# A change to a kernel

A Trainium2 kernel in raw Bass. Each change is traced through the code before it is run; then its result is given, and at the end why.

## The inputs

From the reference program:

~~~python
D_MODEL = 1024
BATCH = 1
SEQ = 256
DEPTH = 2
N_MIXERS = 2
N_RET_LAYERS = (DEPTH + 1) // 2
N_CONV_LAYERS = DEPTH // 2
RET_HEADS = D_MODEL // 256
RET_QK_DIM = D_MODEL // RET_HEADS
RET_V_DIM = 2 * D_MODEL // RET_HEADS
RET_CHUNK = 128
ROPE_BASE = 10000.0
CONV_WIDTH = 31
FF_DIM = 7 * D_MODEL // 2
N_EXPERTS = 8
TOP_K = 2
EPS = 1e-6
kernel_name = "hybrid_retention_conformer_moe"
_drawn_inputs = setup_inputs
def setup_inputs(seed: int = 0) -> dict:
    key = jax.random.key(seed)
    ks = jax.random.split(key, 20)
    f32 = jnp.float32
    D, F, E = D_MODEL, FF_DIM, N_EXPERTS
    ret_in = 2 * RET_HEADS * RET_QK_DIM + 2 * RET_HEADS * RET_V_DIM
    ret_v = RET_HEADS * RET_V_DIM
    def nrm(k, shape, fan_in):
        return jax.random.normal(k, shape, f32) * (fan_in ** -0.5)
    def gain(k, shape):
        return 1.0 + 0.02 * jax.random.normal(k, shape, f32)
    def bias(k, shape):
        return 0.02 * jax.random.normal(k, shape, f32)
    return {
        "x": jax.random.normal(ks[0], (BATCH, SEQ, D), f32),
        "positions": jnp.broadcast_to(jnp.arange(SEQ, dtype=jnp.int32)[None, :], (BATCH, SEQ)),
        "norm_mix_g": gain(ks[1], (DEPTH, D)),
        "norm_ffn_g": gain(ks[2], (DEPTH, D)),
        "final_norm_g": gain(ks[3], (D,)),
        "ret_w_in": nrm(ks[4], (N_RET_LAYERS, D, ret_in), D),
        "ret_w_out": nrm(ks[5], (N_RET_LAYERS, ret_v, D), ret_v),
        "conv_w_pw1": nrm(ks[6], (N_CONV_LAYERS, D, 2 * D), D),
        "conv_b_pw1": bias(ks[7], (N_CONV_LAYERS, 2 * D)),
        "conv_w_dw": nrm(ks[8], (N_CONV_LAYERS, CONV_WIDTH, D), CONV_WIDTH),
        "conv_b_dw": bias(ks[9], (N_CONV_LAYERS, D)),
        "conv_ln_g": gain(ks[10], (N_CONV_LAYERS, D)),
        "conv_ln_b": bias(ks[11], (N_CONV_LAYERS, D)),
        "conv_w_pw2": nrm(ks[12], (N_CONV_LAYERS, D, D), D),
        "conv_b_pw2": bias(ks[13], (N_CONV_LAYERS, D)),
        "ffn_w_gu": nrm(ks[14], (N_RET_LAYERS, D, 2 * F), D),
        "ffn_w_down": nrm(ks[15], (N_RET_LAYERS, F, D), F),
        "moe_w_router": nrm(ks[16], (N_CONV_LAYERS, D, E), D),
        "moe_w_gu": nrm(ks[17], (N_CONV_LAYERS, E, D, 2 * F), D),
        "moe_w_down": nrm(ks[18], (N_CONV_LAYERS, E, F, D), F),
    }
def setup_inputs(seed=0):
    import zlib
    import numpy as np
    out = dict(_drawn_inputs(seed))
    spreads = {}
    factors = {'final_norm_g': 9.07,
     'conv_b_pw1': 3.942,
     'conv_ln_g': 2.844,
     'conv_ln_b': 6.661,
     'conv_b_pw2': 4.827}
    for name, (base, spread) in spreads.items():
        noise = np.random.default_rng([zlib.crc32(name.encode()), seed]).standard_normal(out[name].shape)
        drawn = base * np.exp(spread * noise) if base else spread * noise
        out[name] = __import__('jax').numpy.asarray(drawn.astype(out[name].dtype))
    for name, factor in factors.items():
        out[name] = (out[name] * factor).astype(out[name].dtype)
    return out
~~~

## The kernel

This version passes the check below. Parts that the changes do not touch are left out, as marked.

~~~python
import numpy as np
import concourse.bass as bass
from concourse import mybir
from contextlib import ExitStack
SEQ, D, P = 256, 1024, 128
TILES = SEQ // P
HEADS, DQK, DV = 4, 256, 512
FF, NE = 3584, 8
TAPS = 31
EPS = 1e-6
BANK = 512
DC = D // P
RAW, SPLIT = 6, 3
BLK = 2048
# ... lines 15 to 19 left out
B_PW2 = B_PW1 + 8
# ... lines 21 to 26 left out
HALF = P // 2
VECTOR_CHUNKS = 4
GROUPS = 2 * (DC - VECTOR_CHUNKS)
EARLY_GROUPS = 5
SHIFTS = (TAPS + 1) // 2
QUARTER = D // 4
# ... lines 33 to 37 left out
def trunk(nc, x, positions, norm_mix_g, norm_ffn_g, final_norm_g, ret_w_in, ret_w_out, conv_w_pw1,
# ... lines 39 to 43 left out
    with ctx:
        ctx.enter_context(nc.allow_non_contiguous_dma(reason="small vectors"))
        cursor = [(nc.sbuf_base + 63) // 64 * 64]
        def at(name, shape, dt, where=None):
            size = int(np.prod(shape[1:])) * 4
            off = cursor[0] if where is None else where
            if where is None:
                cursor[0] += (size + 63) // 64 * 64
            assert off + size <= nc.sbuf_usable_end, (name, off + size)
            return nc.alloc_sbuf_tensor_at(name, shape, dt, offset=off)
        raw = [at(f"raw{i}", [P, BLK], f32) for i in range(RAW)]
        whi = [at(f"whi{i}", [P, BLK], f32r) for i in range(SPLIT)]
        wlo = [at(f"wlo{i}", [P, BLK], f32r) for i in range(SPLIT)]
        res = at("res", [P, TILES, D], f32)
        z_at = cursor[0]
        z = at("z", [P, TILES, D], f32)
# ... lines 60 to 63 left out
        gains = at("gains", [P, 2, D], f32)
        mats = at("mats", [P, 6, P], f32)
        ident, earlier, ones, iota, fold, share = (mats[:, i, :] for i in range(6))
# ... lines 67 to 69 left out
        wdwT = at("wdwT", [P, TAPS * DC], f32)
        ss = at("ss", [P, 2], f32)
        group_bias = at("group_bias", [P, GROUPS], f32, cursor[0] - 32)
# ... lines 73 to 75 left out
        lnv = at("lnv", [P, 2, 2], f32)
        mhalf = at("mhalf", [P, 8], f32)
        stage_at = cursor[0]
        o_at = stage_at
        gain_rows = at("gain_rows", [DC, P], f32, o_at)
        gain_cols = at("gain_cols", [P, DC], f32, o_at + 512)
        qk = at("qk", [P, 2, TILES, D], f32, o_at)
# ... lines 83 to 95 left out
        S = at("S", [P, 2, 384], f32, r_at + 8192)
# ... lines 97 to 103 left out
        hT = at("hT", [P, 4, TILES, 2 * P], f32r, stage_at)
        hTh, hTl, hTmix = hT[:, :, :, 0:P], hT[:, :, :, P:2 * P], hT[:, :, :, HALF:HALF + P]
        sgate = at("sgate", [P, TILES, BANK], f32, stage_at + 8192)
        hid = at("hid", [P, TILES, BANK], f32, stage_at + 12288)
# ... lines 108 to 112 left out
        conv_at = stage_at + 16384
        sig_tiles = [at("sig0", [P, 2, SEQ], f32, stage_at + 8192),
# ... lines 115 to 117 left out
        unread = at("unread", [P, TILES, D], f32, conv_at + 16384)
        unread3 = at("unread3", [P, TILES, D], f32, conv_at)
        uT = at("uT", [P, VECTOR_CHUNKS, PAD + SEQ], f32, stage_at + 10240)
        most_phases = at("most_phases", [P, GROUPS - 1, PHASE], f32, gains_at)
        last_phases = at("last_phases", [P, PHASE], f32, stage_at + 14816)
        phases = [most_phases[:, g, :] for g in range(GROUPS - 1)] + [last_phases[:, :]]
        group_taps = at("group_taps", [P, GROUPS, TAPS + 1], f32, conv_at + 46208)
        group_mats = [at(f"group_mats{g}", [P, SHIFTS * P], f32, where) for g, where in enumerate(
# ... lines 126 to 131 stand in the diff
        yh = at("yh", [P, 2, D], f32r, m_at)
        yl = at("yl", [P, 2, D], f32r, m_at + 8192)
        spare = [at("spare0", [P, BLK], f32, m_at), at("spare1", [P, BLK], f32, conv_at + 8192),
                 at("spare2", [P, BLK], f32, m_at + 8192), at("spare3", [P, BLK], f32, conv_at + 16384)]
        ring = raw + spare
        onehot = at("onehot", [P, TILES, 2 * P], f32r, m_at + 16384)
# ... lines 138 to 153 left out
        zeros = at("zeros", [P, BANK], f32r, m_at + 24000)
        z_rows = nc.dram_tensor("z_rows", (SEQ + 1, D), f32, kind="Internal").ap()
        table = nc.dram_tensor("slot_table", (2 * NE * P, 1), f32, kind="Internal").ap()
        by_slot = table.rearrange("(p n) o -> p (n o)", p=P)
        xg = at("xg", [P, 4, D], f32, conv_at)
# ... lines 159 to 163 left out
        both = at("both", [P, TILES], f32, m_at + 21760)
# ... lines 165 to 170 left out
        last_yh = at("last_yh", [P, D], f32r, conv_at + 8192)
        last_yl = at("last_yl", [P, D], f32r, conv_at + 12288)
        xb0 = at("xb0", [P, DC, 2 * P], f32r, conv_at + 16384)
        xb1 = at("xb1", [P, DC, 2 * P], f32r, z_at)
        acc = at("acc", [P, D], f32, m_at + 12288)
# ... lines 176 to 180 left out
        bank = [ctx.enter_context(nc.psum_tensor(f"bank{i}", [P, BANK], f32)) for i in range(8)]
        def sem(name):
            return ctx.enter_context(nc.semaphore(name))
        arrived = [sem(f"arrived{i}") for i in range(RAW)]
        spare_in = [sem(f"spare_in{i}") for i in range(len(spare))]
        hi_done = sem("hi_done")
        lo_done = sem("lo_done")
        pe_done = sem("pe_done")
# ... lines 189 to 231 left out
        u_done = sem("u_done")
# ... lines 233 to 235 left out
        tap_done = sem("tap_done")
        tap_seq = sem("tap_seq")
        y_pe = sem("y_pe")
        pad_set = sem("pad_set")
        y_done = sem("y_done")
        mu_ps = sem("mu_ps")
        yc_done = sem("yc_done")
        sq_done = sem("sq_done")
# ... lines 244 to 250 stand in the diff
        vl_done = sem("vl_done")
        identr_done = sem("identr_done")
        hT32_done = sem("hT32_done")
        hT32b_done = sem("hT32b_done")
        lg_ps = sem("lg_ps")
        lg_max = sem("lg_max")
# ... lines 257 to 260 left out
        moe_set = sem("moe_set")
# ... lines 262 to 321 left out
        idle = wlo[SPLIT - 1][:, 0:BANK]
# ... lines 323 to 335 left out
        def home(block, six=0):
            turn_of = block - B_MOE
            if not isinstance(six, int) or not 0 <= turn_of < MOE_BLOCKS:
                return block % RAW
            return FIRST_RING[turn_of % (len(ring) if turn_of < MOE_BLOCKS - RAW else MOE_BLOCKS - RAW)]
        def user_before(block):
            return max((b for b in range(block) if home(b) == home(block)), default=-1)
        def landings(block, six=0):
            place = home(block, six)
            split_in_two = sum(home(b) == place for b in range(B_PW1, min(B_PW2, block + 1)))
            if isinstance(six, int) and block < B_MOE + MOE_BLOCKS:
                return sum(home(b) == place for b in range(block + 1)) + split_in_two
            count = block // RAW + 1 + split_in_two
            if block >= B_MOE:
                first = range(B_MOE, B_MOE + MOE_BLOCKS)
                count += sum(home(b) == place for b in first) - sum(b % RAW == place for b in first)
# ... lines 352 to 357 left out
        def absolute(block, six):
            return (block + 6 * six, 0) if isinstance(six, int) else (block, six)
# ... lines 360 to 374 left out
        def _(sp):
# ... lines 376 to 378 left out
            def load(base, src, six=0):
# ... lines 380 to 382 left out
                if before >= 0:
                    sp.wait_ge(lo_done, before + 1 + 6 * six)
                elif place == RAW:
                    sp.wait_ge(lnb_ps, 1)
                elif place == RAW + 2:
                    sp.wait_ge(lo_done, B_MOE + 1)
# ... lines 389 to 425 left out
            for b in range(8):
                q, half = b // 2, b % 2
                sp.wait_ge(lo_done, B_PW1 + b - RAW + 1)
# ... lines 429 to 496 left out
        def _(pool):
            nc.gpsimd.memset(idle[:, :].bitcast(f32), 0.0).then_inc(idle_set, 1)
            nc.gpsimd.memset(ident, 0.0).then_inc(ident_set, 1)
# ... lines 500 to 520 left out
            nc.gpsimd.memset(zeros[:, :].bitcast(f32), 0.0).then_inc(moe_set, 1)
            nc.gpsimd.memset(onehotT[:, :, :].bitcast(f32), 0.0).then_inc(moe_set, 1)
            nc.gpsimd.memset(comb[:, :, 0:1], 0.0).then_inc(moe_set, 1)
# ... lines 524 to 527 left out
            nc.gpsimd.memset(plan[:, 0:2, 0:1], 0).then_inc(moe_set, 1)
            pool.wait_ge(var_sb, 1)
            nc.gpsimd.tensor_tensor(lnv[:, 1, :], lnv[:, 0, :], mhalf[:, 0:2], ALU.pow).then_inc(lnr_done, 1)
# ... lines 531 to 539 left out
            def own(ins):
                seq[0] += 1
                ins.then_inc(pool_seq, 1)
# ... lines 543 to 545 left out
            nc.gpsimd.dma_start(z_rows[SEQ:SEQ + 1, :].rearrange("o (a n) -> (o a) n", a=2),
                                zeros[0:2, :].bitcast(f32)).then_inc(table_set, 16)
# ... lines 548 to 616 left out
        def _(act):
            seq = [0]
            def own(ins):
                seq[0] += 1
                ins.then_inc(act_seq, 1)
# ... lines 622 to 643 left out
            def hi(base, six=0):
# ... lines 645 to 647 left out
                if base >= SPLIT:
                    act.wait_ge(whi_read, base - SPLIT + 1 + 6 * six)
                    act.wait_ge(lo_done, base - SPLIT + 1 + 6 * six)
                nc.scalar.activation(whi[base % SPLIT][:, :], ring[place][:, :], ACT.Copy).then_inc(hi_done, 1)
# ... lines 652 to 672 left out
            def vg(n):
# ... lines 674 to 678 left out
                for t in range(TILES):
                    dst = (v if n < 8 else sg)[:, n % 4, t, :]
                    last = nc.scalar.activation(dst, bank[2 * (n % 3) + t][:, :], ACT.Copy if n < 8 else ACT.Silu,
                                                scale=rstd[:, t:t + 1])
# ... lines 683 to 702 left out
            def gate(h):
                for t in range(TILES):
                    act.wait_ge(o_free, 2 * h + t + 1)
                    act.wait_ge(gr_rstd, h + 1)
                    nc.scalar.activation(o[:, h, t, :], o[:, h, t, :], ACT.Copy,
                                         scale=gr[:, 1, 2 * h + t:2 * h + t + 1]).then_inc(gated, 1)
# ... lines 709 to 736 left out
            def silu(s, before, tiles, scaled=False):
# ... lines 738 to 740 left out
                for t in range(tiles):
                    if scaled:
                        act.wait_ge(rstd_done, 4)
                        last = nc.scalar.activation(sgate[:, t, :], bank[t][:, :], ACT.Silu, scale=rstd[:, t:t + 1])
# ... lines 745 to 800 left out
            def group_mat(g, shares=(0, TAPS + 1)):
                for j in range(*shares):
                    last = nc.scalar.activation(group_mats[g][:, j * HALF:(j + 1) * HALF], fold[:, 0:HALF], ACT.Copy,
                                                scale=group_taps[:, g, j:j + 1])
                if shares[1] == TAPS + 1:
                    last.then_inc(late_mats, 1)
            def split_phases(c):
                act.wait_ge(u_done, c + 1)
                act.wait_ge(pad_set, GROUPS + 1)
                for h in range(2):
                    g = 2 * (c - VECTOR_CHUNKS) + h
                    for r in range(2):
                        last = nc.scalar.activation(phases[g][r * HALF:(r + 1) * HALF, PAD // 2:PHASE],
# ... lines 814 to 822 stand in the diff
                                                    bank[c][lanes, h * P:(h + 1) * P], ACT.Identity,
                                                    bias=group_bias[lanes, g:g + 1])
                last.then_inc(y_pe, 1)
            hi(B_PW1 + 2)
            hi(B_PW1 + 3)
            hi(B_PW1 + 4)
            gate_sigmoid(0)
            act.wait_ge(early_mats, EARLY_GROUPS)
            group_mat(5, (0, 8))
            hi(B_PW1 + 5)
# ... lines 833 to 837 left out
            group_mat(5, (24, TAPS + 1))
            gate_sigmoid(2)
            hi(B_PW2)
# ... lines 841 to 849 left out
            hi(B_PW2 + 1)
            tap_out(5)
            hi(B_PW2 + 2)
            tap_out(6)
            tap_out(7)
            act.dma_start(gains[:, 0, :], final_norm_g.partition_broadcast(P)).then_inc(L["gain4"], 16)
            nc.scalar.activation(warm[:, 0:1], smallT[:, 0:1], ACT.Silu)
# ... lines 857 to 865 stand in the diff
                                         scale=smallT[:, DC + c:DC + c + 1]))
                nc.scalar.activation(xh[:, c, :, :], y[:, c, :].rearrange("p (t n) -> p t n", t=TILES), ACT.Copy).then_inc(vh_done, 1)
            hi(B_PW2 + 3)
            hi(B_MOE)
            hi(B_MOE + 1)
            def hT32_evac(t, q):
# ... lines 872 to 883 left out
            for t in range(TILES):
                act.wait_ge(z_done, 12 + 2 * t + 2)
                act.wait_ge(rstd_done, 6 + t + 1)
                nc.scalar.activation(z[:, t, :], z[:, t, :], ACT.Copy, scale=rstd[:, t:t + 1]).then_inc(zn_done, 1)
            nc.scalar.activation(identr[:, :], ident, ACT.Copy).then_inc(identr_done, 1)
# ... lines 889 to 1100 left out
            def part_full(e, part, tiles):
# ... lines 1102 to 1105 left out
                if part == PARTS - 1:
# ... lines 1107 to 1112 left out
            def solo_body(e, need):
                if isinstance(e, int):
                    for part in range(PARTS):
                        with act.If(need < 1):
                            part_few(e, part)
                        with act.Else():
                            with act.If(need > 1):
                                part_full(e, part, 2)
                            with act.Else():
                                part_full(e, part, 1)
# ... lines 1123 to 1195 left out
        def _(dve):
            seq = [0]
            def own(ins):
                seq[0] += 1
                ins.then_inc(dve_seq, 1)
                dve.wait_ge(dve_seq, seq[0])
            def lo(base, six=0):
                base, six = absolute(base, six)
                dve.wait_ge(hi_done, base + 1 + 6 * six)
                if base >= SPLIT:
# ... lines 1206 to 1211 stand in the diff
                    nc.vector.tensor_scalar(ms[:, t:t + 1], half_ms[:, t, 0:1], EPS, half_ms[:, t, 1:2], ALU.add,
                                            ALU.add).then_inc(ms_done, 1)
                    return
                nc.vector.tensor_scalar(ms[:, t:t + 1], ss[:, t:t + 1], 1.0 / D, EPS, ALU.mult, ALU.add).then_inc(ms_done, 1)
            def normalise(k, t, halves=(0, 1)):
                dve.wait_ge(L[f"gain{k}"], 16)
                dve.wait_ge(rstd_done, 2 * k + t + 1)
                for h in halves:
                    cols = slice(h * BANK, (h + 1) * BANK)
# ... lines 1221 to 1228 left out
            def xl_evac(k, tiles=range(TILES)):
                for t in tiles:
                    for q in range(2):
                        dve.wait_ge(xh_done, 4 * k + 2 * t + q + 1)
                        nc.vector.tensor_tensor(xl[:, 4 * q:4 * q + 4, t, :],
                                                bank[2 * t + q][:, :].rearrange("p (c n) -> p c n", c=4),
                                                xh[:, 4 * q:4 * q + 4, t, :].bitcast(f32),
                                                ALU.subtract).then_inc(xl_done, 1)
            def xl_first(t):
                for q in range(2):
                    dve.wait_ge(xh_done, 2 * t + q + 1)
                    nc.vector.tensor_tensor(xl[:, 4 * q:4 * q + 4, t, :],
                                            z[:, t, q * BANK:(q + 1) * BANK].rearrange("p (c n) -> p c n", c=4),
                                            xh[:, 4 * q:4 * q + 4, t, :].bitcast(f32), ALU.subtract).then_inc(xl_done, 1)
            def gain_first(t):
                for q in range(2):
                    dve.wait_ge(zT_done, 2 * t + q + 1)
                    nc.vector.tensor_tensor(z[:, t, q * BANK:(q + 1) * BANK].rearrange("p (c n) -> p c n", c=4),
                                            bank[2 * t + q][:, :].rearrange("p (c n) -> p c n", c=4),
                                            gain_cols[:, 4 * q:4 * q + 4].unsqueeze(2).to_broadcast([P, 4, P]),
# ... lines 1249 to 1281 left out
            def rope(n):
# ... lines 1283 to 1289 left out
                for t in range(TILES):
# ... lines 1291 to 1293 left out
                    cos = cs[:, 0, t, :].unsqueeze(1).to_broadcast([P, 4, P])
                    sin = cs[:, 1, t, :].unsqueeze(1).to_broadcast([P, 4, P])
# ... lines 1296 to 1300 left out
                    nc.vector.tensor_tensor(dst[:, :, 0, :], ah[:, :, 0, :], bh[:, :, 1, :], ALU.subtract)
# ... lines 1302 to 1322 left out
            def head(h):
# ... lines 1324 to 1332 left out
                for t in range(TILES):
                    m = 2 * h + t
                    nc.vector.scalar_tensor_tensor(o[:, h, t, :], bank[OB[h] + t][:, :], mv[:, m, 0:1], sg[:, h, t, :],
                                                   ALU.subtract, ALU.mult).then_inc(o_free, 1)
            def oTl_evac(h):
                for t in range(TILES):
                    dve.wait_ge(oTh_done, 2 * h + t + 1)
                    dst = oTl3 if h == HEADS - 1 else oTl[:, 4 * h:4 * h + 4, :]
                    nc.vector.tensor_tensor(dst[:, :, t * P:(t + 1) * P],
                                            bank[6 + t][:, :].rearrange("p (c n) -> p c n", c=4),
                                            oTh[:, 4 * h:4 * h + 4, t * P:(t + 1) * P].bitcast(f32),
                                            ALU.subtract).then_inc(oTl_done, 1)
# ... lines 1345 to 1429 left out
            def vl(c):
                dve.wait_ge(vh_done, c + 1)
                nc.vector.tensor_tensor(xl[:, c, :, :], y[:, c, :].rearrange("p (t n) -> p t n", t=TILES),
                                        xh[:, c, :, :].bitcast(f32), ALU.subtract).then_inc(vl_done, 1)
# ... lines 1434 to 1437 left out
            def group_tables():
                for h in range(2):
                    of = slice(h * HALF, (h + 1) * HALF)
                    for r in range(2):
                        lanes = slice(r * HALF, (r + 1) * HALF)
                        nc.vector.tensor_copy(
                            group_taps[lanes, h:GROUPS:2, 1 - r:TAPS + 1 - r],
                            wdwT[of, :].rearrange("p (k c) -> p c k", c=DC)[:, VECTOR_CHUNKS:DC, :])
                        nc.vector.tensor_copy(group_bias[lanes, h:GROUPS:2], smallT[of, VECTOR_CHUNKS:DC])
                nc.vector.memset(group_taps[0:HALF, :, 0:1], 0.0)
                own(nc.vector.memset(group_taps[HALF:P, :, TAPS:TAPS + 1], 0.0))
            def early_mat(g):
                nc.vector.tensor_tensor(group_mats[g][:, :].rearrange("p (j n) -> p j n", n=HALF),
                                        fold[:, 0:HALF].unsqueeze(1).to_broadcast([P, TAPS + 1, HALF]),
                                        group_taps[:, g, :].unsqueeze(2).to_broadcast([P, TAPS + 1, HALF]),
# ... lines 1453 to 1463 left out
            def hTl_chunks(half, signal):
                for t in range(TILES):
                    last = nc.vector.tensor_tensor(hT[:, 2 * half:2 * half + 2, t, P:2 * P],
                                                   bank[2 + t][:, half * SEQ:(half + 1) * SEQ].rearrange("p (c n) -> p c n", c=2),
                                                   hT[:, 2 * half:2 * half + 2, t, 0:P].bitcast(f32), ALU.subtract)
# ... lines 1469 to 1482 left out
            def glu(q):
                for m in range(2):
                    c = 2 * q + m
                    dve.wait_ge(sig_done, c + 1)
                    u = uT[:, c, PAD:PAD + SEQ] if c < VECTOR_CHUNKS else y[:, c, :]
                    nc.vector.scalar_tensor_tensor(u, bank[pw1_bank(q) + m][:, 0:SEQ],
                                                   smallT[:, 3 * DC + c:3 * DC + c + 1], sig(c),
                                                   ALU.add, ALU.mult).then_inc(u_done, 1)
            done = [0] * VECTOR_CHUNKS
            count = [0]
            def tap(c, k):
                if k:
                    dve.wait_ge(tap_seq, done[c])
                else:
                    dve.wait_ge(u_done, c + 1)
                w = wdwT[:, k * DC + c:k * DC + c + 1]
                if k == 0:
                    ins = nc.vector.tensor_scalar(y[:, c, :], uT[:, c, 0:SEQ], w, smallT[:, c:c + 1], ALU.mult, ALU.add)
                else:
                    ins = nc.vector.scalar_tensor_tensor(y[:, c, :], uT[:, c, k:k + SEQ], w, y[:, c, :], ALU.mult, ALU.add)
                ins.then_inc(tap_seq, 1)
# ... lines 1504 to 1529 left out
                tap(1, 20 + k)
                if k < 1:
                    tap(2, 13)
                else:
                    tap(3, 4 + k)
# ... lines 1535 to 1552 stand in the diff
                if c >= 2:
                    vl(c - 2)
                if c in (4, 6):
                    lo(B_PW2 + c // 2 - 1)
            for c in range(DC - 2, DC):
                vl(c)
            lo(B_PW2 + 3)
# ... lines 1560 to 1565 left out
            def add_halves(t):
                for h in range(2):
                    cols = slice(h * BANK, (h + 1) * BANK)
# ... lines 1569 to 1588 left out
            own(nc.vector.tensor_tensor(pairs[0], lg[:, :, :].unsqueeze(2).to_broadcast([P, TILES, NE, NE]),
                                        lg[:, :, :].unsqueeze(3).to_broadcast([P, TILES, NE, NE]), ALU.is_ge))
            own(nc.vector.tensor_tensor(w64[:, 1, :, :], w64[:, 0, :, :],
                                        route[:, 0:64].unsqueeze(1).to_broadcast([P, TILES, 64]), ALU.mult))
            own(nc.vector.tensor_tensor(pairs[0], pairs[1], pairs[1].rearrange("p t a b -> p t b a"), ALU.subtract))
            own(nc.vector.reduce_sum(rk[:, 1, :, :], pairs[0], AX.X))
            nc.vector.scalar_tensor_tensor(rk[:, 4, :, :], rk[:, 1, :, :], NE - 2.5,
                                           iota[:, 0:NE].unsqueeze(1).to_broadcast([P, TILES, NE]),
                                           ALU.add, ALU.is_lt).then_inc(sel_done, 1)
            for t in range(TILES):
                own(nc.vector.max(srt[:, t, :], lg[:, t, :]))
                dve.wait_ge(rstd_done, 6 + t + 1)
                last = nc.vector.tensor_scalar(rk[:, 7, t, :], lg[:, t, :], srt[:, t, 0:1], rstd[:, t:t + 1],
                                               ALU.subtract, ALU.mult)
# ... lines 1603 to 1623 left out
            dve.wait_ge(moe_set, 4)
# ... lines 1625 to 1631 left out
            own(nc.vector.tensor_tensor(planf[:, 4, 0:1], planf[:, 1, 0:1], planf[:, 2, 0:1], ALU.subtract))
# ... lines 1633 to 1635 left out
            def xl_gathered(e, banks=bank):
                for q in range(2):
                    dve.wait_ge(xeh_done, 2 * e + q + 1)
                    nc.vector.tensor_tensor(xl[:, 4 * q:4 * q + 4, 0, :], banks[q][:, :].rearrange("p (c n) -> p c n", c=4),
                                                   xh[:, 4 * q:4 * q + 4, 0, :].bitcast(f32), ALU.subtract).then_inc(xel_done, 1)
# ... lines 1641 to 1684 left out
            def y_lo(e):
                for n in range(2):
                    dve.wait_ge(yh_done, 2 * e + n + 1)
                    cols = slice(n * BANK, (n + 1) * BANK)
                    nc.vector.tensor_tensor(yl[:, 0, cols], DOWN[0][n][:, :], yh[:, 0, cols].bitcast(f32),
                                            ALU.subtract).then_inc(yl_done, 1)
# ... lines 1691 to 1737 left out
            def hidT_lo(s):
                dve.wait_ge(hTh_done, s)
                nc.vector.tensor_tensor(hT[:, :, 0, P:P + HALF], hidT, hT[:, :, 0, HALF:P].bitcast(f32),
                                        ALU.subtract).then_inc(hTl_done, 1)
# ... lines 1742 to 1860 left out
            def side_y_lo():
                for n in range(2):
                    dve.wait_ge(yh_done, 2 * SIDE + n + 1)
                    cols = slice(n * BANK, (n + 1) * BANK)
                    nc.vector.tensor_tensor(yl[:, 0, cols], SIDE_DOWN[0][n][:, :], yh[:, 0, cols].bitcast(f32),
                                            ALU.subtract).then_inc(yl_done, 1)
                dve.wait_ge(side_yh_done, 1)
                nc.vector.tensor_tensor(yl[:, 1, :], acc[:, :], yh[:, 1, :].bitcast(f32), ALU.subtract).then_inc(side_yl_done, 1)
# ... lines 1869 to 1999 left out
            for n in range(2):
                dve.wait_ge(yh_done, 2 * NE + n + 1)
                cols = slice(n * BANK, (n + 1) * BANK)
                nc.vector.tensor_tensor(last_yl[:, cols], DOWN[0][n][:, :], last_yh[:, cols].bitcast(f32),
                                        ALU.subtract).then_inc(yl_done, 1)
# ... lines 2005 to 2015 left out
        def _(pe):
# ... lines 2017 to 2031 left out
            def columns(base, acc, half, ready=None, tiles=TILES, six=0):
                pe.wait_ge(hi_done, base + 1 + 6 * six)
# ... lines 2034 to 2038 left out
                pe.wait_ge(lo_done, base + 1 + 6 * six)
# ... lines 2040 to 2057 left out
            def rows(base, ah, al, first_chunk, start, stop, six=0, banks=DOWN):
                pe.wait_ge(hi_done, base + 1 + 6 * six)
# ... lines 2060 to 2062 left out
                pe.wait_ge(lo_done, base + 1 + 6 * six)
# ... lines 2064 to 2066 left out
            def last_rows(base, ah, al, first_chunk, banks, between=None, ready=None, al_from=0):
                for t in range(TILES):
                    for r in range(2):
                        if t == 0:
                            if ready is not None:
                                ready(r)
                            pe.wait_ge(hi_done, base + r + 1)
# ... lines 2074 to 2076 left out
                        if t == 0:
                            pe.wait_ge(lo_done, base + r + 1)
# ... lines 2079 to 2087 left out
            def block_columns(base, dst, half, t, kind, six, final=False):
# ... lines 2089 to 2091 left out
                pe.wait_ge(lo_done, base + 1 + 6 * six)
                return columns_lo(base, dst, half, t, kind)
            def expert_gates(base, half, need, six):
                pe.wait_ge(hi_done, base + 1 + 6 * six)
# ... lines 2096 to 2101 left out
            def expert_ups(base, half, need, six):
                pe.wait_ge(hi_done, base + 1 + 6 * six)
# ... lines 2104 to 2131 left out
            def block_rows(base, first_chunk, stop, t, kind, six, down=DOWN, start=False, hid_T=hT, final=False):
# ... lines 2133 to 2135 left out
                pe.wait_ge(lo_done, base + 1 + 6 * six)
                return rows_lo(base, first_chunk, stop, t, kind, down, hid_T)
            def expert_rows(base, first_chunk, stop, need, six):
                pe.wait_ge(hi_done, base + 1 + 6 * six)
# ... lines 2140 to 2173 left out
            nc.tensor.transpose(bank[4][:, 0:DC], gain_rows[:, :], ident[0:DC, 0:DC]).then_inc(gain_ps, 1)
# ... lines 2175 to 2178 left out
            for n in range(3):
# ... lines 2180 to 2183 left out
                if n == 0:
# ... lines 2185 to 2189 left out
                    nc.tensor.transpose(bank[4][:, 256:304], small[:, :], ident[0:48, 0:48]).then_inc(small_ps, 1)
# ... lines 2191 to 2320 left out
            for t in range(TILES):
                for half in range(2):
                    base = B_FFN + half
                    if t == 0:
                        pe.wait_ge(hi_done, base + 1)
# ... lines 2326 to 2329 left out
                    if t == 0:
                        pe.wait_ge(lo_done, base + 1)
# ... lines 2332 to 2364 left out
            def channels(q, half):
                base = B_PW1 + 2 * q + half
                acc = [bank[pw1_bank(q) + m][:, 0:SEQ].rearrange("p (t n) -> p t n", t=TILES) for m in range(4)]
                pe.wait_ge(hi_done, base + 1)
                if q == 0:
                    pe.wait_ge(xh_done, 11 + half)
                for m in range(4):
                    for c in range(4):
                        kc, wh = 4 * half + c, whi[base % SPLIT][:, c * BANK + m * P:c * BANK + (m + 1) * P]
# ... lines 2374 to 2376 left out
                for m in range(4):
                    for c in range(4):
                        kc, wh = 4 * half + c, whi[base % SPLIT][:, c * BANK + m * P:c * BANK + (m + 1) * P]
                        last = nc.tensor.matmul(acc[m], wh, xl[:, kc, :, :], start=False, stop=False)
                last.then_inc(whi_read, 1)
                pe.wait_ge(lo_done, base + 1)
                for m in range(4):
                    for c in range(4):
                        kc, wl = 4 * half + c, wlo[base % SPLIT][:, c * BANK + m * P:c * BANK + (m + 1) * P]
                        last = nc.tensor.matmul(acc[m], wl, xh[:, kc, :, :], start=False, stop=kc == DC - 1)
                last.then_inc(pe_done, 1)
            for q in range(4):
                if q >= 2:
# ... lines 2390 to 2395 stand in the diff
                c, h = VECTOR_CHUNKS + g // 2, g % 2
                pe.wait_ge(phases_done, g // 2 + 1)
                if g < EARLY_GROUPS:
                    pe.wait_ge(early_mats, g + 1)
                else:
                    pe.wait_ge(late_mats, g - EARLY_GROUPS + 1)
                for m in range(SHIFTS):
                    last = nc.tensor.matmul(bank[c][:, h * P:(h + 1) * P], group_mats[g][:, m * P:(m + 1) * P],
# ... lines 2404 to 2426 stand in the diff
                for c in range(2):
                    kc = 2 * r + c
                    for part, ready in ((xh, vh_done), (xl, vl_done)):
                        pe.wait_ge(ready, kc + 1)
                        for t in range(TILES):
                            for n in range(2):
                                last = nc.tensor.matmul(DOWN[t][n][:, :], part[:, kc, t, :],
                                                        whi[base % SPLIT][:, c * D + n * BANK:c * D + (n + 1) * BANK],
                                                        start=kc == 0 and ready is vh_done, stop=False)
                last.then_inc(whi_read, 1)
                pe.wait_ge(lo_done, base + 1)
                for t in range(TILES):
                    for c in range(2):
                        for n in range(2):
                            last = nc.tensor.matmul(DOWN[t][n][:, :], xh[:, 2 * r + c, t, :],
                                                    wlo[base % SPLIT][:, c * D + n * BANK:c * D + (n + 1) * BANK],
# ... lines 2443 to 2446 left out
            for t in range(TILES):
                for c in range(DC):
                    if c % 4 == 0:
                        pe.wait_ge(res_half, 2 * t + c // 4 + 1)
                    last = nc.tensor.transpose(bank[2 * t + c // 4][:, c % 4 * P:(c % 4 + 1) * P],
                                               res[:, t, c * P:(c + 1) * P], ident)
# ... lines 2453 to 2462 left out
                        else:
                            pe.wait_ge(hT32_done, 3)
                    last = nc.tensor.matmul(bank[4 + t][0:NE, 0:P], wr[:, c, :], hT32[:, c, t * P:(t + 1) * P],
                                            start=c == 0, stop=c == DC - 1)
                last.then_inc(lgT_ps, 1)
            for t in range(TILES):
# ... lines 2469 to 2477 stand in the diff
            nc.tensor.matmul(bank[5][:, 0:2 * NE], earlier, rk[:, 4, :, :].rearrange("p t e -> p (t e)"),
                             start=True, stop=False)
            nc.tensor.matmul(bank[5][:, NE:2 * NE], ones, rk[:, 4, 0, :], start=False, stop=True).then_inc(rank_ps, 1)
            for t in range(TILES):
                last = nc.tensor.matmul(bank[6][:, 0:NE], ones, rk[:, 4, t, :], start=t == 0, stop=t == TILES - 1)
            last.then_inc(rank_ps, 1)
            keep_busy(3)
# ... lines 2485 to 2494 left out
            def turn_rows(buffer, banks, halfway=None):
                for c in range(DC):
                    last = nc.tensor.transpose(banks[c // 4][:, c % 4 * P:(c % 4 + 1) * P], xg[:, buffer, c * P:(c + 1) * P],
                                               ident)
# ... lines 2499 to 2501 left out
            def side_gather():
                pe.wait_ge(side_rows_in, 32)
                for c in range(DC):
                    for t in range(TILES):
                        at_ = c % 2 * SEQ + t * P
                        last = nc.tensor.transpose(SCAT_SIDE[c // 2][:, at_:at_ + P], xg[:, 2 + t, c * P:(c + 1) * P], ident)
# ... lines 2508 to 2514 left out
            def scatter(e, tiles, banks=SCAT, back=onehotT, halves=(0, 1)):
                for n in halves:
                    cols = slice(n * BANK, (n + 1) * BANK)
# ... lines 2518 to 2535 left out
            def opening_gates(e, need):
                six = STEPS * e
                for half in range(2):
                    base = B_MOE + half
                    pe.wait_ge(xel_done, 2 * e + half + 1)
                    pe.wait_ge(hi_done, base + 1 + 6 * six)
# ... lines 2542 to 2548 left out
            def expert(e, need):
# ... lines 2550 to 2572 left out
                for n in range(2):
                    nc.tensor.matmul(DOWN[0][n][:, :], zeros[:, 0:P], zeros[:, :], start=True, stop=False)
# ... lines 2575 to 2603 left out
            pe.wait_ge(moe_set, 4)
# ... lines 2605 to 2617 left out
            def main_columns(base, dst, half, need, six):
                pe.wait_ge(hi_done, base + 1 + 6 * six)
# ... lines 2620 to 2635 left out
            def main_rows(base, first_chunk, stop, need, six):
                pe.wait_ge(hi_done, base + 1 + 6 * six)
# ... lines 2638 to 2660 left out
            def side_columns(base, half, need, six):
                pe.wait_ge(hi_done, base + 1 + 6 * six)
# ... lines 2663 to 2667 left out
            def side_fold(need, n):
                pe.wait_ge(gate1_out, n)
                with pe.If(need > 2):
                    nc.tensor.matmul(SIDE_BANKS[1][:, :], ident, side_hid[:, 1, :], start=True, stop=True).then_inc(gate1_ps, 1)
# ... lines 2672 to 2680 left out
            def side_rows(base, r, need, six):
                pe.wait_ge(hi_done, base + 1 + 6 * six)
# ... lines 2683 to 2832 left out
~~~

## The check

Each version is built for the chip and then run in the instruction-level simulator with its race detector on. The run must end, and the outputs must be finite and agree with the reference within bounds. A version can fail by a data race, a semaphore race, a deadlock, NaN or inf, wrong values, a read of memory that it has not written, or a refusal by the build. The simulator fills memory that was never written with NaN and refuses most reads of bytes that still belong to an earlier tile.

## Change 1, to the kernel above

~~~diff
--- before.py
+++ after.py
@@ -126,6 +126,7 @@
             [conv_at + 32768, conv_at, conv_at + 8192, conv_at + 16384, conv_at + 24576, stage_at, xt_at, xt_at + 8192])]
         bias2 = at("bias2", [P, D], f32, conv_at + 16384 + 9152 + 8192)
         warm = lnv[:, 0, :]
+        early_sum = at("early_sum", [P, 2, SEQ], f32, stage_at + 8192)
         diag = at("diag", [P, 8, P], f32, stage_at + 8192)
         hT32 = at("hT32", [P, DC, SEQ], f32, conv_at + 16384)
         m_at = conv_at + 24576
@@ -244,7 +245,7 @@
         var_ps = sem("var_ps")
         var_sb = sem("var_sb")
         lnr_done = sem("lnr_done")
-        lnd_done = sem("lnd_done")
+        sum_done = sem("sum_done")
         lnb_ps = sem("lnb_ps")
         yn_done = sem("yn_done")
         vh_done = sem("vh_done")
@@ -814,9 +815,9 @@
                                                     y[h * HALF:(h + 1) * HALF, c, r:SEQ:2], ACT.Copy)
                 last.then_inc(phases_done, 1)
             def tap_out(c):
-                act.wait_ge(tap_done, 2 * (c - VECTOR_CHUNKS) + 2)
                 for h in range(2):
                     g = 2 * (c - VECTOR_CHUNKS) + h
+                    act.wait_ge(tap_done, g + 1)
                     for part in range(2):
                         lanes = slice(part * HALF, (part + 1) * HALF)
                         last = nc.scalar.activation(y[h * HALF:(h + 1) * HALF, c, 1 - part:SEQ:2],
@@ -857,9 +858,6 @@
             for c in range(DC):
                 act.wait_ge(yc_done, c + 1)
                 nc.scalar.activation(sq[:, c, :], y[:, c, :], ACT.Square).then_inc(sq_done, 1)
-            for t in range(TILES):
-                act.wait_ge(lnr_done, 1)
-                nc.scalar.activation(diag[:, t, :], ident, ACT.Copy, scale=lnv[:, 1, t:t + 1]).then_inc(lnd_done, 1)
             for c in range(DC):
                 act.wait_ge(yn_done, c + 1)
                 own(nc.scalar.activation(y[:, c, :], y[:, c, :], ACT.Silu, bias=smallT[:, 2 * DC + c:2 * DC + c + 1],
@@ -1206,6 +1204,15 @@
                     dve.wait_ge(pe_done, base - SPLIT + 1 + 6 * six)
                 nc.vector.tensor_tensor(wlo[base % SPLIT][:, :], ring[home(base, six)][:, :],
                                         whi[base % SPLIT][:, :].bitcast(f32), ALU.subtract).then_inc(lo_done, 1)
+            def lo_half(base, part):
+                cols = slice(part * D, (part + 1) * D)
+                if part == 0:
+                    dve.wait_ge(hi_done, base + 1)
+                    dve.wait_ge(pe_done, base - SPLIT + 1)
+                ins = nc.vector.tensor_tensor(wlo[base % SPLIT][:, cols], ring[home(*absolute(base, 0))][:, cols],
+                                              whi[base % SPLIT][:, cols].bitcast(f32), ALU.subtract)
+                if part == 1:
+                    ins.then_inc(lo_done, 1)
             def mean_square(k, t):
                 dve.wait_ge(ss_done, 2 * k + t + 1)
                 if k in (2, 4):
@@ -1535,18 +1542,30 @@
             for k in range(16):
                 tap(2, 14 + k)
                 tap(3, 15 + k)
+                if k == 8:
+                    nc.vector.tensor_tensor(early_sum[:, 0, :], y[:, 0, :], y[:, 1, :], ALU.add).then_inc(sum_done, 1)
+                if k == 12:
+                    dve.wait_ge(y_pe, 1)
+                    dve.wait_ge(sum_done, 1)
+                    nc.vector.tensor_tensor(early_sum[:, 0, :], early_sum[:, 0, :], y[:, VECTOR_CHUNKS, :],
+                                            ALU.add).then_inc(sum_done, 1)
             tap(2, 30)
-            lo(B_PW2)
+            dve.wait_ge(tap_seq, TAPS * VECTOR_CHUNKS)
+            nc.vector.tensor_tensor(early_sum[:, 1, :], y[:, 2, :], y[:, 3, :], ALU.add).then_inc(sum_done, 1)
+            dve.wait_ge(sum_done, 3)
+            nc.vector.tensor_tensor(early_sum[:, 0, :], early_sum[:, 0, :], early_sum[:, 1, :], ALU.add).then_inc(sum_done, 1)
             dve.wait_ge(L["wr"], 16)
             nc.vector.tensor_tensor(wr[:, :, :], wr[:, :, :], smallT[:, 5 * DC:6 * DC].unsqueeze(2).to_broadcast([P, DC, NE]),
                                     ALU.mult).then_inc(wr_done, 1)
             dve.wait_ge(mu_ps, 1)
             for c in range(DC):
                 nc.vector.tensor_tensor(y[:, c, :], y[:, c, :], bank[0][:, 0:SEQ], ALU.subtract).then_inc(yc_done, 1)
+            lo_half(B_PW2, 0)
             dve.wait_ge(var_ps, 1)
             own(nc.vector.scalar_tensor_tensor(diag[:, 0:TILES, :], bank[1][:, 0:SEQ].rearrange("p (t n) -> p t n", t=TILES),
                                                EPS, ident.unsqueeze(1).to_broadcast([P, TILES, P]), ALU.add, ALU.mult))
             nc.vector.reduce_sum(lnv[:, 0, :], diag[:, 0:TILES, :], AX.X).then_inc(var_sb, 1)
+            lo_half(B_PW2, 1)
             dve.wait_ge(lnb_ps, 1)
             for c in range(DC):
                 nc.vector.tensor_tensor(y[:, c, :], y[:, c, :], bank[3][:, 0:SEQ], ALU.mult).then_inc(yn_done, 1)
@@ -2390,6 +2409,9 @@
                     pe.wait_ge(u_done, 2 * q - 2)
                 for half in range(2):
                     channels(q, half)
+            def keep_busy(products):
+                for _ in range(products):
+                    nc.tensor.matmul(bank[7][:, :], zeros[:, 0:P], zeros[:, :], start=True, stop=True)
             def mean_sum(c, first, last):
                 return nc.tensor.matmul(bank[0][:, 0:SEQ], share, y[:, c, :], start=first, stop=last)
             for g in range(GROUPS):
@@ -2404,23 +2426,24 @@
                                             phases[g][:, m:m + P], start=m == 0, stop=m == SHIFTS - 1)
                 last.then_inc(tap_done, 1)
             pe.wait_ge(u_done, 8)
-            pe.wait_ge(tap_seq, 91)
-            mean_sum(0, True, False)
-            mean_sum(1, False, False)
-            for n in range(DC - VECTOR_CHUNKS):
+            for n in range(1, DC - VECTOR_CHUNKS):
                 pe.wait_ge(y_pe, n + 1)
-                mean_sum(VECTOR_CHUNKS + n, False, False)
-            pe.wait_ge(tap_seq, TAPS * VECTOR_CHUNKS)
-            mean_sum(2, False, False)
-            mean_sum(3, False, True).then_inc(mu_ps, 1)
+                mean_sum(VECTOR_CHUNKS + n, n == 1, False)
+            pe.wait_ge(sum_done, 4)
+            nc.tensor.matmul(bank[0][:, 0:SEQ], share, early_sum[:, 0, :], start=False, stop=True).then_inc(mu_ps, 1)
+            pe.wait_ge(moe_set, 1)
+            keep_busy(3)
             for c in range(DC):
                 pe.wait_ge(sq_done, c + 1)
                 last = nc.tensor.matmul(bank[1][:, 0:SEQ], share, sq[:, c, :], start=c == 0, stop=c == DC - 1)
             last.then_inc(var_ps, 1)
+            keep_busy(8)
+            pe.wait_ge(lnr_done, 1)
             for t in range(TILES):
-                pe.wait_ge(lnd_done, t + 1)
-                last = nc.tensor.matmul(bank[3][:, t * P:(t + 1) * P], ones, diag[:, t, :], start=True, stop=True)
+                last = nc.tensor.matmul(bank[3][:, t * P:(t + 1) * P], lnv[:, 1, t:t + 1].to_broadcast([P, P]), ident,
+                                        start=True, stop=True)
             last.then_inc(lnb_ps, 1)
+            keep_busy(6)
             for r in range(4):
                 base = B_PW2 + r
                 pe.wait_ge(hi_done, base + 1)
@@ -2469,9 +2492,6 @@
                 pe.wait_ge(lgT_done, t + 1)
                 last = nc.tensor.transpose(bank[6][:, t * NE:(t + 1) * NE], lgT[:, t * P:(t + 1) * P], ident[0:NE, 0:NE])
             last.then_inc(lg_ps, 1)
-            def keep_busy(products):
-                for _ in range(products):
-                    nc.tensor.matmul(bank[7][:, :], zeros[:, 0:P], zeros[:, :], start=True, stop=True)
             pe.wait_ge(moe_set, 4)
             keep_busy(6)
             pe.wait_ge(sel_done, 1)
~~~

### Trace

1. Hunks in order.
 - `early_sum`: new [P,2,256] f32 name, 2048 bytes at stage_at+8192.
 - `lnd_done` becomes `sum_done`.
 - `tap_out`: one wait on `2*(c-4)+2` becomes a wait on `g + 1` before each half of `bank[c]`.
 - ACT loses its two `diag` activations.
 - DVE gains `lo_half`, covering wlo columns 0:1024 and 1024:2048.
 - The last tap loop gains sums at k=8 and k=12, then two more. `lo(B_PW2)` is split around the variance.
 - PE: `keep_busy` moves up and writes bank 7 from `zeros`. The mean sum uses chunks 5, 6, 7 plus `early_sum`. The rstd broadcast uses `lnv` as stationary operand.
 - The old `keep_busy` definition goes.

2. Who shares the `early_sum` bytes? The range is stage_at+8192 to +10240. `sig0` has the same range, and `diag[:, 0:2, :]` is its first 1024 bytes. `uT` starts at +10240. `group_mats[5]` is 16*128*4 = 8192 bytes from stage_at, so it ends at +8192. Are the `sig0` readers finished? The printed DVE code from the last loop onward has no `glu`, so all glus are issued earlier on DVE, and by k=8 DVE has waited on `tap_seq` for taps issued after them, which covers their reads; each glu waited on `sig_done` for the ACT writer. `diag` is written after `mu_ps` and `var_ps`, and PE's read of `early_sum` is the matmul that increments `mu_ps`. The overlay holds.

3. Are y0 and y1 final at k=8? The removed PE wait of 91 fits chunk 0 with 31 taps, chunk 1 with 31, chunk 2 with 14 (0 to 13) and chunk 3 with 15 (0 to 14). In the last loop k=0 issues taps 92 and 93, k=7 issues 106 and 107, and k=8 issues 108 and 109. If `done[3]` holds the number of that chunk's last tap, as the passing chain needs, tap 109 waits for 107. That covers tap(1,30), number 90. The sum therefore reads completed data.

4. k=12: `dve.wait_ge(y_pe, 1)` then `dve.wait_ge(sum_done, 1)`. The first y_pe increment belongs to `tap_out(4)`, whose last activation completes chunk 4. After k=15 and tap(2,30), the wait is 31*4 = 124, so y2 and y3 are complete. The third sum increments to 3, the wait is 3, and the fourth sum makes 4. All increments come from one engine in order, so each threshold has one meaning.

5. Can the y_pe wait deadlock? The call of `tap_out(4)` lies in lines left out, before or among the printed ACT sequence. `hi(B_PW2)` needs `lo_done` of block B_PW1+5, `hi(B_PW2 + 1)` that of B_PW1+6, and `hi(B_PW2 + 2)` that of B_PW1+7. None needs the delayed lo of B_PW2. The first to need that is `hi(B_PW2 + 3)`, after the silus, while `lo_half(B_PW2, 1)` needs only work before them. No cycle shows.

6. `lo_half`: part 0 waits `hi_done` and `pe_done` as `lo` does. `absolute(base, 0)` gives (base, 0), and `home` gives base % 6. The two parts cover 2048 columns, and only part 1 increments, after part 0 in DVE's FIFO. PE sees `lo_done` only after both.

7. Mean: n=1 starts bank 0 with chunk 5, then come 6 and 7, then `early_sum` with 0 to 4 stops it. That is eight chunks, each once. `u_done, 8` still frees bank 0. DVE's in-place subtraction follows `mu_ps`, which follows y_pe of 4 and sum_done of 4, so no y reader or writer is left behind.

8. `keep_busy(3)`: is bank 7 free? y_pe of 4 means `tap_out(7)` has read it. `moe_set` of 1 comes from the first printed moe_set memset, `zeros`, on Pool, before `pool.wait_ge(var_sb, 1)`. Lines 500 to 520 are left out; no printed wait there depends on these products. `zeros` is at conv_at+48576, past `group_taps` ending at conv_at+47232. Later products also write bank 7, which DVE does not read in this stretch.

9. Broadcast: lhsT[k,m] = lnv[k,1,t] for every m, and the moving operand is the identity, so out[m,n] = lnv[n,1,t]. This is what ones times diag gave. `lnr_done` orders the Pool write before the PE read. Both operands are f32 in SBUF with partitions in dim 0. The Trainium skill does not say that a zero column step is barred. The removed ACT waits guarded only `diag`.

10. Back to `tap_out`. PE's loop writes `bank[c][:, h * P:(h + 1) * P]` with c = 4 + g//2, and increments `tap_done` after each group's sixteen products. Take c=7: g=6 writes bank 7 columns 0:128 and makes tap_done 7. g=7 then writes columns 128:256 of the same bank, on all partitions. Its waits are `phases_done` of 4 and `late_mats` of 3, neither tied to ACT's read. ACT for h=0 now needs only `act.wait_ge(tap_done, g + 1)`, that is 7, and reads `bank[c][lanes, h * P:(h + 1) * P]`. So may ACT read bank 7 while PE writes it? No line orders them. The old wait of 8 did.

11. Does the column split save it? The bytes are disjoint, and g=7's start flag clears bits rather than the finished data of g=6, so values alone would survive. But the Trainium skill's PSUM page states that a TensorE write and a ScalarE read on one bank and 32-partition quadrant collide even at disjoint columns, raising an error and often returning wrong data. Both ACT parts read 64 partitions that PE also writes. The same holds for c=4 (g=0 read against g=1), 5 and 6 whenever ACT arrives between the increments. For c=7, ACT comes straight from `tap_out(6)`, so it can well be waiting when g=6 ends, and g=7 still has sixteen fp32 products to stream.

12. Weighing. The sums, the overlay, the counts, the mean and the rstd broadcast all close. The remaining fault is the unordered PE write and ACT read of one PSUM bank in `tap_out`, possible for every chunk and likeliest for 6 and 7. The doubt is whether the race detector judges by bank or by bytes; by bytes the version would pass. The forecast is a PSUM bank conflict.

Verdict before the run: it fails with a data race (chance of passing: 42 in 100).

### Result

The version failed with a data race.

~~~text
PsumBankConflict: PSUM bank conflict (core 0): Activation READ(bank4) and the earlier PE WRITE(bank4) both use PSUM bank 4, partitions 0-31, and nothing orders them: the earlier instruction is PE instruction #2401 and engine Activation is only synchronized with PE instructions through #2385.
Prior Instruction I-9500 :  PE Matmult out=[dt.float32@bank4_set+128:[[512, 128], [1, 128]]] in=[dt.float32@most_phases_109_set+158:[[1001, 128], [1, 128]], dt.float32@group_mats1_113_set+1920:[[2048, 128], [1, 128]]] start_tensor_calc=False stop_tensor_calc=True tile_size=(128, 128) tile_position=(0, 0)  update:S[tap_done]++1
Current Instruction I-2022 : ACT Activation wait:S[tap_done]>=1 out=[dt.float32@y_104_set+1025:[[2048, 64], [2, 128]]] in=[dt.float32@bank4_set:[[512, 64], [1, 128]], dt.float32@group_bias_71_set:[[8, 64], [1, 1]], 1, 0] func=ActivationFunctionType.Identity 
~~~

## Trying a fix

Steps 10 and 11 found it: Activation, released by tap_done>=1, reads bank4 columns 0:128. It is synchronized only through PE #2385, sixteen products before #2401, which is g=1's last product (group_mats1+1920, m=15) into bank4+128. Both halves' count must be awaited first.

~~~diff
--- before.py
+++ after.py
@@ -816,7 +816,7 @@
                 last.then_inc(phases_done, 1)
             def tap_out(c):
+                act.wait_ge(tap_done, 2 * (c - VECTOR_CHUNKS) + 2)
                 for h in range(2):
                     g = 2 * (c - VECTOR_CHUNKS) + h
-                    act.wait_ge(tap_done, g + 1)
                     for part in range(2):
                         lanes = slice(part * HALF, (part + 1) * HALF)
~~~

With tap_done at 2, 4, 6 and 8 for chunks 4 to 7, both groups of a bank are finished before Activation reads it. Products for the next chunk go to another bank. The wait at k=12 on y_pe then needs g=1 as well, whose inputs likely precede it on DVE. A fault hidden behind this one, in the new sums, in bank 7's extra products or in the stationary broadcast, remains the main risk, though the printed waits order each of them. Chance of passing: 87 in 100.

The patched version passed the check.

The pass confirms that waiting for both groups orders bank 4's read, and it settles nothing about the chip. The patch cures the fault but gives up the start after each first half. "Both halves' count must be awaited first" is too strong: separate banks would also do. "the printed waits order each of them" is too: `done` updates and Pool lines are left out. The forecast's "then needs g=1 as well" is wrong as a difference: `last.then_inc(y_pe, 1)` comes after the `h` = 1 reads, which already waited for a `tap_done` of 2 in the failing version, so the patch adds nothing to what the wait at k=12 needs. Its "likely precede it on DVE" is a guess at left-out lines.

## Why change 1 failed

The deciding rule is bank by 32-partition quadrant, bytes aside. The message applies it to disjoint columns, and the Trainium skill's PSUM page states it for a TensorE write against a ScalarE read. Before the change, the wait for `2 * (c - VECTOR_CHUNKS) + 2` put both groups of a bank ahead of its read.

On a chip (not run), overlap raises `PSUM_COLLISION`, and the read mostly returns wrong data. The harm depends on timing.

The trace in hindsight. The forecast was right. Step 10 decided it by finding no wait between ACT's first-half read and PE's second-half write, and step 11 added the bank-and-quadrant rule. Step 10 worked on chunk 7. The message names chunk 4, which step 11 also listed.

The result settles step 12's doubt: the detector does not judge by bytes, since the columns named are disjoint. Step 3 rested on left-out `done` updates, step 5 on the unseen call of `tap_out(4)`, and step 8 on left-out Pool lines. Step 9 took the zero column step as allowed because nothing barred it, which proves nothing; the build and the simulator accepted it in the patched version. Step 12's "likeliest for 6 and 7" is a guess at timing that the run does not bear out. The patched version keeps the sums, the broadcast and `keep_busy` as traced, and it passed.

To carry over. When a wait for a whole PSUM bank is split so that a reader starts after the first half, check whether TensorE's next write goes to the same bank and 32-partition quadrant. Disjoint columns do not separate them.
